# A change to a kernel

A Trainium2 kernel in Tile. Each change is traced through the code before it is run; then its result is given, and at the end why.

## The inputs

From the reference program:

~~~python
D_MODEL = 1024
BATCH = 1
SEQ = 2048
DEPTH = 1
HEAD_DIM = 64
SSM_WIDTH = 3 * D_MODEL // 8
FFT_WIDTH = D_MODEL // 4
ATT_WIDTH = D_MODEL - SSM_WIDTH - FFT_WIDTH
SSM_GROUP = 16
SSM_GROUPS = SSM_WIDTH // SSM_GROUP
SSM_STATE = 64
FFT_HEADS = FFT_WIDTH // HEAD_DIM
N_Q_HEADS = ATT_WIDTH // HEAD_DIM
N_KV_HEADS = 2
GQA_GROUP = N_Q_HEADS // N_KV_HEADS
KV_WIDTH = N_KV_HEADS * HEAD_DIM
IN_WIDTH = SSM_WIDTH + FFT_WIDTH + ATT_WIDTH + 2 * KV_WIDTH
WINDOW = 128
BLOCK = 128
KV_SPAN = 3 * BLOCK
D_FF = ((8 * D_MODEL // 3 + 255) // 256) * 256
DT_MIN = 1e-3
DT_MAX = 1e-1
RMS_EPS = 1e-6
NEG_INF = -1e30
kernel_name = 'hybrid_s5_fnet_swa_convffn_encoder'
_drawn_inputs = setup_inputs
def setup_inputs(seed: int = 0) -> dict:
    key = jax.random.key(seed)
    ks = iter(jax.random.split(key, 32))
    nrm = lambda shape, scale: scale * jax.random.normal(next(ks), shape, jnp.float32)
    L, D, G, P = DEPTH, D_MODEL, SSM_GROUPS, SSM_STATE
    lam_im_base = jnp.pi * jnp.arange(P, dtype=jnp.float32)
    return {
        'x': nrm((BATCH, SEQ, D), 1.0),
        'c': nrm((BATCH, D), 1.0),
        'w_ada': nrm((L, D, 6 * D), 0.5 * D ** -0.5),
        'b_ada': nrm((L, 6 * D), 0.01),
        'g_pre_mix': 1.0 + nrm((L, D), 0.05),
        'g_post_mix': 1.0 + nrm((L, D), 0.05),
        'g_pre_ffn': 1.0 + nrm((L, D), 0.05),
        'g_post_ffn': 1.0 + nrm((L, D), 0.05),
        'w_in': nrm((L, D, IN_WIDTH), D ** -0.5),
        'lam_re': -0.5 + nrm((L, 2, G, P), 0.01),
        'lam_im': lam_im_base + nrm((L, 2, G, P), 0.01),
        'log_dt': jax.random.uniform(next(ks), (L, 2, G), jnp.float32,
                                     minval=math.log(DT_MIN), maxval=math.log(DT_MAX)),
        'b_re': nrm((L, 2, G, P, SSM_GROUP), (2 * SSM_GROUP) ** -0.5),
        'b_im': nrm((L, 2, G, P, SSM_GROUP), (2 * SSM_GROUP) ** -0.5),
        'c_re': nrm((L, G, SSM_GROUP, P), (2 * P) ** -0.5),
        'c_im': nrm((L, G, SSM_GROUP, P), (2 * P) ** -0.5),
        'd_skip': nrm((L, SSM_WIDTH), 1.0),
        'w_glu': nrm((L, SSM_WIDTH, SSM_WIDTH), SSM_WIDTH ** -0.5),
        'w_fft': nrm((L, FFT_HEADS, HEAD_DIM, HEAD_DIM), HEAD_DIM ** -0.5),
        'sink': nrm((L, N_Q_HEADS), 1.0),
        'w_out': nrm((L, D, D), D ** -0.5),
        'w_up': nrm((L, D, 2 * D_FF), D ** -0.5),
        'conv_w': nrm((L, 3, 2 * D_FF), 3 ** -0.5),
        'conv_b': nrm((L, 2 * D_FF), 0.01),
        'w_down': nrm((L, D_FF, D), D_FF ** -0.5),
    }
def setup_inputs(seed=0):
    import zlib
    import numpy as np
    out = dict(_drawn_inputs(seed))
    spreads = {}
    factors = {'b_ada': 3.643,
     'g_post_ffn': 2.819,
     'lam_re': 64.0,
     'log_dt': 24.76,
     'b_re': 22.984,
     'b_im': 23.968,
     'conv_b': 8.0,
     'lam_im': 8.0,
     'c_re': 8.0,
     'c_im': 8.0}
    for name, (base, spread) in spreads.items():
        noise = np.random.default_rng([zlib.crc32(name.encode()), seed]).standard_normal(out[name].shape)
        drawn = base * np.exp(spread * noise) if base else spread * noise
        out[name] = __import__('jax').numpy.asarray(drawn.astype(out[name].dtype))
    for name, factor in factors.items():
        out[name] = (out[name] * factor).astype(out[name].dtype)
    return out
~~~

## The kernel

This version passes the check below. Parts that the changes do not touch are left out, as marked.

~~~python
import math
from contextlib import ExitStack
import numpy as np
import concourse.bass as bass
import concourse.tile as tile
from concourse import mybir
F32 = mybir.dt.float32
F16 = mybir.dt.float16
I32 = mybir.dt.int32
AF = mybir.ActivationFunctionType
ALU = mybir.AluOpType
X = mybir.AxisListType.X
P = 128
T = 2048
KD = 8
NFF = 22
UB = 1028
SW = 256.0
SA = 16.0
ISC = 1.0 / (SW * SA)
DELTA = 8e-6
LOG2E = 1.4426950408889634
MAGIC = 12582912.0
# ... lines 24 to 28 left out
PI_SAFE = 3.1415925
SIN_C = [(-1.0) ** k / math.factorial(2 * k + 1) for k in range(6, 0, -1)]
COS_C = [(-1.0) ** k / math.factorial(2 * k) for k in range(7, 0, -1)]
EXP_C = [1.0 / 5040, 1.0 / 720, 1.0 / 120, 1.0 / 24, 1.0 / 6, 0.5, 1.0]
HI, LO = 0, 1
class Fut:
    def __init__(self):
        self.t, self.val, self.done = 0.0, None, False
    def set(self, t, val=None):
        self.t, self.val, self.done = t, val, True
class Sem:
    def __init__(self, n):
        self.free = [0.0] * n
    def give(self, t, n=1):
        self.free += [t] * n
        self.free.sort()
class Sched:
    def __init__(self):
        self.clk = {}
        self.procs = []
        self.fresh = []
        self.seq = 0
    def spawn(self, gen, prio=0):
        self.seq += 1
        p = [prio, self.seq, gen, None, True]
        self.fresh.append(p)
# ... lines 55 to 72 left out
    def run(self):
        while True:
            moved = True
            while moved:
                moved = False
                while self.fresh:
                    p = self.fresh.pop(0)
                    if self._advance(p, None):
                        self.procs.append(p)
                        self.procs.sort(key=lambda q: (q[0], q[1]))
                    moved = True
                for p in list(self.procs):
                    r = p[3]
                    if r[0] == "w" and r[1].done:
                        val = r[1].t
                    elif r[0] == "acq" and len(r[1].free) >= r[2] + (r[3] if len(r) > 3 else 0):
                        n = r[2]
                        val = r[1].free[n - 1]
# ... lines 91 to 99 left out
            for p in self.procs:
# ... lines 101 to 103 left out
                st = max(self.clk.get(r[0], 0.0), r[2])
                if best is None or st < best[0] - 1e-9:
                    best = (st, p)
            assert best is not None, ("emission is stuck", [(p[1], p[2].__qualname__, p[3]) for p in self.procs])
            st, p = best
            r = p[3]
# ... lines 110 to 112 left out
def cols(ap):
    n = 1
    for d in ap.shape[1:]:
        n *= d
    return n
class Builder:
    UNITS = 48
    PTAGS = {"z": 3, "s": 4, "m": 1}
    LAT = 0.12
    ATT_SLACK = (0.0, 10.0)
    NORM_SLACK = 2.0
    def __init__(self, tc, ctx, A, O):
        self.tc, self.nc, self.A, self.O = tc, tc.nc, A, O
        nc = self.nc
        self.V, self.S, self.G, self.PE, self.SP = nc.vector, nc.scalar, nc.gpsimd, nc.tensor, nc.sync
        self.n = 0
        self.cpool = ctx.enter_context(tc.tile_pool(name="cst", bufs=1))
        self.pool = ctx.enter_context(tc.tile_pool(name="main", bufs=1))
        self.psum = ctx.enter_context(tc.tile_pool(name="ps", bufs=1, space=bass.MemoryType.PSUM))
        self.dram = ctx.enter_context(tc.tile_pool(name="dr", bufs=1, space=bass.MemoryType.DRAM))
        self.sc = Sched()
        self.bank = {k: Sem(n) for k, n in self.PTAGS.items()}
    def nm(self, s):
        self.n += 1
        return f"{s}_{self.n}"
    def u(self, shape, dt=F32):
        full = UB * 4 // (2 if dt == F16 else 4)
        cnt = int(np.prod(shape))
        assert cnt <= full, (shape, dt)
        t = self.pool.tile([P, full], dt, tag="u", name=self.nm("u"), bufs=self.UNITS)
        return self.shape(t[:, :cnt], shape)
    @staticmethod
    def shape(v, shape):
        names = "abcde"[:len(shape)]
        if len(shape) == 1:
            return v
        return v.rearrange(f"p ({' '.join(names)}) -> p {' '.join(names)}", **dict(zip(names, shape)))
    def ps(self, tag):
        return self.psum.tile([P, 512], F32, tag="p" + tag, name=self.nm("ps" + tag), bufs=self.PTAGS[tag])
    def const(self, shape, dt=F32, name="c"):
        return self.cpool.tile(list(shape), dt, name=self.nm(name))
    def dt(self, shape, dt):
        return self.dram.tile(list(shape), dt, name=self.nm("d"))
    def dma(self, t, out, in_, rows=None):
        nbytes = out.shape[0] * cols(out) * (2 if out.dtype == F16 else 4)
        t = yield ("Q", max(0.5, nbytes / 340e3), t)
        self.SP.dma_start(out, in_)
        return t + 2.0
    def act(self, t, out, in_, func, **kw):
        t = yield ("A", 0.2 + 0.00084 * cols(out), t)
        self.S.activation(out, in_, func, **kw)
        return t + self.LAT
    def tt(self, t, out, a, b, op, eng="V"):
        t = yield (eng, 0.07 + (0.00105 if eng == "V" else 0.0022) * cols(out), t)
        (self.V if eng == "V" else self.G).tensor_tensor(out, a, b, op)
        return t + self.LAT
    def ts(self, t, out, a, s1, s2, op0, op1=None, eng="V"):
        t = yield (eng, 0.12 + (0.0008 if eng == "V" else 0.001) * cols(out), t)
        e = self.V if eng == "V" else self.G
        if op1 is None:
            e.tensor_scalar(out, a, s1, s2, op0)
        else:
            e.tensor_scalar(out, a, s1, s2, op0, op1)
        return t + self.LAT
    def stt(self, t, out, a, s, b, op0, op1):
        t = yield ("V", 0.13 + 0.00105 * cols(out), t)
        self.V.scalar_tensor_tensor(out, a, s, b, op0, op1)
        return t + self.LAT
    def cast(self, t, out, a, eng="G"):
        if eng == "G":
            return self.ts(t, out, a, 1.0, 1.0, ALU.mult, ALU.mult, eng="G")
        return self.act(t, out, a, AF.Copy)
    def scan(self, t, out, d0, d1):
        t = yield ("V", 0.1 + 0.00105 * cols(out), t)
        self.V.tensor_tensor_scan(out, d0, d1, 0.0, ALU.mult, ALU.add)
        return t + self.LAT
    def mset(self, t, out, v, eng="V"):
        t = yield (eng, 0.06 + 0.0003 * cols(out), t)
        (self.V if eng == "V" else self.G).memset(out, v)
        return t + self.LAT
    def mm(self, t, ops):
        c = 0.0
        for o, a, b, _, _ in ops:
            n = cols(o)
            c += max(0.426, 0.001676 * n) if a.dtype == F32 else max(0.056, 0.000422 * n)
        t = yield ("PE", c, t)
        for o, a, b, st, sp in ops:
            self.PE.matmul(o, a, b, start=st, stop=sp)
        return t + self.LAT
    def mm3(self, t, out, w, rhs, first=True, last=True):
        (wh, wl), (rh, rl) = w, rhs
        return self.mm(t, [(out, wh, rh, first, False), (out, wl, rh, False, False), (out, wh, rl, False, last)])
    def wstream(self, items, q, lead, raw):
        for (src, n), f in zip(items, q):
            t = yield ("acq", lead, 1)
            tr = yield ("acq", raw, 1)
            wf = self.u([n, P])
            w = self.u([2, n, P], F16)
            t = yield from self.dma(max(t, tr), wf, src.rearrange("p (k m) -> p k m", k=n))
            t = yield from self.act(t, w[:, HI], wf, AF.Copy, scale=SW)
            t = yield from self.stt(t, w[:, LO], wf, SW, w[:, HI], ALU.mult, ALU.subtract)
            raw.give(t)
            f.set(t, w)
    def weights(self, items, lead, raw=2, prio=0):
        q = [Fut() for _ in items]
        ls = Sem(lead)
        self.sc.spawn(self.wstream(items, q, ls, Sem(raw)), prio)
        return q, ls
    def rnorm(self, t, ssq, cn, r, s, slack=0.0):
        tb = yield ("acq", self.bank["m"], 1)
        p = self.ps("m")[:, :cn]
        t = yield from self.mm(max(t + slack, tb), [(p, self.ones, ssq, True, True)])
        t = yield from self.act(t, r, p, AF.Abs_reciprocal_sqrt)
        t = yield from self.act(t, s, r, AF.Square)
        t = yield from self.stt(t, s, p, -0.5, s, ALU.mult, ALU.mult)
        self.bank["m"].give(t)
        t = yield from self.stt(t, r, s, 1.5, r, ALU.add, ALU.mult)
        return t
    def mod_scale(self, slots):
        A = self.A
        self.a1 = self.const([P, 8])
        g16, b1 = self.const([P, 8]), self.const([P, 8])
        one, row = self.const([1, 1]), self.const([1, 512])
        yield from self.mset(0, one, 1.0)
        t = yield ("w", self.f_cst)
        yield from self.ts(t, g16, self.gains[:, 0], SA, None, ALU.mult)
        t0 = yield from self.ts(t, b1, self.bada[:, 8:16], 1.0, None, ALU.add)
        for h in range(2):
            o = slice(4 * h, 4 * h + 4)
            ws = []
            for q in range(4):
                ta = yield ("acq", slots, 1)
                w = self.u([2, 512])
                ta = yield from self.dma(ta, w, A["w_ada0"][h, q].rearrange("p (a b) -> p a b", a=2))
                ws.append((w, ta))
            self.f_ml[h].set(ta)
            tb = yield ("acq", self.bank["s"], 2)
            ps, pc = self.ps("s"), self.ps("s")
            t = max(t0, tb)
            for q, (w, ta) in enumerate(ws):
                t = yield from self.mm(max(t, ta), [(ps[0:1], self.ccol[:, 2 * q + j:2 * q + j + 1], w[:, j],
                                                     q == 0 and j == 0, q == 3 and j == 1) for j in range(2)])
                slots.give(t)
            t = yield from self.act(t, row, ps[0:1], AF.Copy)
            t = yield from self.mm(t, [(pc[:, j:j + 1], row[:, j * P:(j + 1) * P], one, True, True)
                                       for j in range(4)])
            t = yield from self.tt(t, self.a1[:, o], pc[:, 0:4], b1[:, o], ALU.add)
            self.bank["s"].give(t, 2)
            t = yield from self.tt(t, self.a1[:, o], self.a1[:, o], g16[:, o], ALU.mult)
            self.f_a1[h].set(t)
    def mod_shift(self, slots):
        A = self.A
        self.s1, mod = self.const([P, 8]), self.const([P, 8])
        yield ("w", self.f_ml[0])
        self.crep = self.u([1024])
        tc_ = yield from self.dma(0, self.crep, A["c"].to_broadcast([P, 1024]))
        for k in range(8):
            if k == 4:
                yield ("w", self.f_ml[1])
            t = yield ("acq", slots, 1)
            w = self.u([1024])
            t = yield from self.dma(t, w, A["w_ada"][k])
            t = yield ("V", 1.2, max(t, tc_))
            self.V.tensor_tensor_reduce(out=w, in0=w, in1=self.crep, op0=ALU.mult, op1=ALU.add, scale=1.0, scalar=0.0,
                                        accum_out=mod[:, k:k + 1])
            slots.give(t)
            o = slice(k, k + 1)
            t = yield from self.ts(t, self.s1[:, o], mod[:, o], self.bada[:, o], SA, ALU.add, ALU.mult)
            ta = yield ("w", self.f_a1[k // 4])
            self.f_as[k].set(max(t, ta))
    def setup(self):
        A = self.A
# ... lines 285 to 295 left out
    def mod_rest(self):
        A, V = self.A, self.V
        mod = self.const([P, 32])
        yield ("w", self.f_as[7])
        for j in range(32):
            w = self.u([1024])
            t = yield from self.dma(0, w, A["w_ada"][8 + j])
            t = yield ("V", 1.2, t)
            V.tensor_tensor_reduce(out=w, in0=w, in1=self.crep, op0=ALU.mult, op1=ALU.add, scale=1.0, scalar=0.0,
                                   accum_out=mod[:, j:j + 1])
        self.gm, self.a2, self.s2, self.gf = (self.const([P, 8]) for _ in range(4))
        t = yield from self.tt(t, mod, mod, self.bada[:, 16:48], ALU.add)
        yield from self.tt(t, self.gm, mod[:, 0:8], self.gains[:, 1], ALU.mult)
        yield from self.tt(t, self.gf, mod[:, 24:32], self.gains[:, 3], ALU.mult)
        yield from self.ts(t, self.s2, mod[:, 8:16], SA, None, ALU.mult)
        t1 = yield from self.ts(t, self.a2, mod[:, 16:24], 1.0, SA, ALU.add, ALU.mult)
        t = yield from self.tt(t1, self.a2, self.a2, self.gains[:, 2], ALU.mult)
        self.f_modr.set(t)
    def affine_split(self, t, x, r, a, b, hi, lo):
        t = yield from self.stt(t, x, x, a, r, ALU.mult, ALU.mult)
        t = yield from self.act(t, hi, x, AF.Identity, bias=b)
        t = yield from self.stt(t, lo, x, b, hi, ALU.add, ALU.subtract)
        return t
    def affine_split2(self, t, x, r, a, b, hi, lo):
        t = yield from self.tt(t, x, x, r, ALU.mult, eng="G")
        t = yield from self.act(t, hi, x, AF.Identity, scale=a, bias=b)
        t = yield from self.act(t, x, x, AF.Identity, scale=a, bias=b)
        t = yield from self.tt(t, lo, x, hi, ALU.subtract)
        return t
    def norm_x(self, c, slots):
        t0 = yield ("acq", slots, 1)
        if c:
            yield ("w", self.f_as[7])
        xs, tx = [], []
        for q in range(4):
            x = self.u([2, 512])
            tx.append((yield from self.dma(t0, x, self.A["x"][:, 2 * q:2 * q + 2, c * 512:(c + 1) * 512])))
            xs.append(x)
        acc = None
        for q in range(4):
            sq = self.u([2, 512])
            t = yield from self.act(tx[q], sq, xs[q], AF.Square)
            if acc is None:
                acc = sq
            else:
                t = yield from self.tt(t, acc, acc, sq, ALU.add, eng="G" if c and q < 3 else "V")
        t = yield from self.stt(t, acc[:, 0], acc[:, 0], DELTA, acc[:, 1], ALU.add, ALU.add)
        rt = self.u([2, 512])
        tr = yield from self.rnorm(t, acc[:, 0], 512, rt[:, 0], rt[:, 1])
        h = self.h[c] = [[self.u([4, 512], F16) for _ in range(2)] for _ in range(2)]
        for q in range(4):
            for k in (2 * q, 2 * q + 1):
                ta = yield ("w", self.f_as[k])
                ta = yield from (self.affine_split2 if k % 2 else self.affine_split)(
                    max(tr, ta), xs[q][:, k % 2], rt[:, 0], self.a1[:, k:k + 1], self.s1[:, k:k + 1],
                    h[HI][k // 4][:, k % 4], h[LO][k // 4][:, k % 4])
                self.f_h[k][c].set(ta)
        slots.give(ta)
    def hk(self, k, c, sl=slice(None)):
        return tuple(self.h[c][x][k // 4][:, k % 4, sl] for x in range(2))
    def ztile(self, w, tw, c, spare=0):
        t = yield ("acq", self.bank["z"], 1, spare)
        ps = self.ps("z")
        t = max(t, tw)
        for k in range(8):
            th = yield ("w", self.f_h[k][c])
            t = yield from self.mm3(max(t, th), ps, (w[:, HI, k], w[:, LO, k]), self.hk(k, c), k == 0, k == 7)
        return ps, t
    def u_evac(self, t, us, ps, m, c, done):
        t = yield from self.act(t, us[:, :, (c % 2) * 64:(c % 2) * 64 + 64], ps.rearrange("p (k t) -> p t k", t=8),
                                AF.Copy, scale=ISC)
        self.bank["z"].give(t)
        if c % 2 == 1:
            k0 = (c // 2) * 128
            for g in range(8):
                t1 = yield from self.dma(t, self.ud[:, m * 8 + g, k0:k0 + 128].rearrange("(t c) k -> c t k", c=16),
                                         us[16 * g:16 * g + 16])
            if c == 3:
                done.set(t1)
    def zstream(self):
        A = self.A
        order = [0, 1, 2, 9, 5, 6, 7, 8, 3, 4, 6, 7, 8]
        wall, lead = self.weights([(A["w_in"][m], 8) for m in order], 3, 1)
        wq = dict(zip(order[:10], wall))
        self.ud = self.dt([P, 24, 256], F32)
        self.f_ud = [Fut() for _ in range(3)]
        uw = []
        for m in range(3):
            t = yield ("w", wq[m])
            uw.append(wq[m].val)
        for c in range(4):
            if c % 2 == 0:
                us = [self.u([8, P]) for _ in range(3)]
            if c == 0:
                tb = yield ("acq", self.bank["z"], 3)
                pss = [self.ps("z") for _ in range(3)]
                for k in range(8):
                    th = yield ("w", self.f_h[k][0])
                    for m in range(3):
                        t = yield from self.mm3(max(th, tb), pss[m], (uw[m][:, HI, k], uw[m][:, LO, k]),
                                                self.hk(k, 0), k == 0, k == 7)
                for m in range(3):
                    self.sc.spawn(self.u_evac(t, us[m], pss[m], m, c, self.f_ud[m]))
            else:
                for m in range(3):
                    ps, t = yield from self.ztile(uw[m], 0, c)
                    self.sc.spawn(self.u_evac(t, us[m], ps, m, c, self.f_ud[m]))
        lead.give(t, 3)
        self.vd = self.dt([P, 2, 16, P], F16)
        t = yield ("w", wq[9])
        w = wq[9].val
        vn = [self.u([16, P], F16) for _ in range(2)]
        for i in range(0, 16, 4):
            t = yield ("acq", self.bank["z"], 1)
            ps = self.ps("z")
            t = max(t, wq[9].t)
            for j in range(4):
                o = ps[:, j * P:(j + 1) * P]
                tk = slice(j * P, (j + 1) * P)
                for k in range(8):
                    t = yield from self.mm3(t, o, self.hk(k, i // 4, tk), (w[:, HI, k], w[:, LO, k]), k == 0, k == 7)
            self.sc.spawn(self.hl_evac(t, ps.rearrange("p (a b) -> p a b", a=4), vn[HI][:, i:i + 4],
                                       vn[LO][:, i:i + 4], SA * ISC, self.f_v[i // 4]))
        lead.give(t)
        self.sc.spawn(self.store2(self.f_v, vn, [self.vd[:, x] for x in range(2)], self.f_vd))
        self.qd, self.kd = self.dt([3, P, 2, T], F16), self.dt([2, 2, 64, T], F16)
        yield ("w", wq[5])
        st, fs = [self.u([T], F16) for _ in range(2)], [Fut() for _ in range(4)]
        for c in range(4):
            ps, t = yield from self.ztile(wq[5].val, wq[5].t, c)
            sl = slice(c * 512, (c + 1) * 512)
            self.sc.spawn(self.hl_evac(t, ps, st[HI][:, sl], st[LO][:, sl], SA * ISC, fs[c]))
        lead.give(t)
        self.sc.spawn(self.store2(fs, st, [self.kd[j].rearrange("a p t -> (a p) t") for j in range(2)], self.f_k))
        for m in range(3):
            t = yield from self.q_tile(m, wq[6 + m], 0)
            lead.give(t)
        for m in (3, 4):
            yield ("w", wq[m])
            w = wq[m].val
            st = [self.u([1024]) for _ in range(2)]
            fs = [Fut() for _ in range(4)]
            for c in range(4):
                ps, t = yield from self.ztile(w, wq[m].t, c)
                self.sc.spawn(self.f_evac(t, ps, st[c // 2][:, (c % 2) * 512:(c % 2) * 512 + 512], fs[c]))
            lead.give(t)
            self.sc.spawn(self.fold(fs, st, self.f_fold[m - 3]))
        self.sc.spawn(self.zrest(wall[10:], lead), 3)
    def zrest(self, wq, lead):
        for c in range(1, 4):
            for m in range(3):
                t = yield from self.q_tile(m, wq[m], c)
                if c == 3:
                    lead.give(t)
        self.f_z.set(t)
    def q_tile(self, m, wf, c):
        yield ("w", wf)
        st, f = self.u([2, 512], F16), Fut()
        ps, t = yield from self.ztile(wf.val, wf.t, c, 2 if c else 0)
        self.sc.spawn(self.hl_evac(t, ps, st[:, HI], st[:, LO], SA * ISC / 8, f), 2)
        self.sc.spawn(self.store2([f], [st], [self.qd[m, :, :, c * 512:(c + 1) * 512]], self.f_qc[c][m]), 2)
        return t
    def hl_evac(self, t, ps, hi, lo, sc, done, tag="z"):
        t = yield from self.act(t, hi, ps, AF.Copy, scale=sc)
        t = yield from self.stt(t, lo, ps, sc, hi, ALU.mult, ALU.subtract)
        self.bank[tag].give(t)
        done.set(t)
    def store2(self, fs, src, dst, done):
        for f in fs:
            yield ("w", f)
        t = max(f.t for f in fs)
        for s, d in zip(src, dst):
            t1 = yield from self.dma(t, d, s)
        done.set(t1)
    def exp48(self, t, out, x, s, ti, m1=None):
# ... lines 471 to 483 left out
        t = yield from self.stt(t, out, a, 1.0, ti.bitcast(F32), ALU.add, ALU.mult)
        if m1 is not None:
            t = yield from self.ts(t, n, ti.bitcast(F32), -1.0, None, ALU.add)
            t = yield from self.tt(t, a, a, ti.bitcast(F32), ALU.mult)
            t = yield from self.tt(t, m1, a, n, ALU.add)
        return t
    def poly(self, t, out, z, cs):
        t = yield from self.ts(t, out, z, cs[0], None, ALU.mult)
        for c in cs[1:]:
            t = yield from self.stt(t, out, out, c, z, ALU.add, ALU.mult)
        return t
    def cmul(self, t, cr, ci, ar, ai, br, bi, s, eng="V"):
        t = yield from self.tt(t, s, ai, bi, ALU.mult, eng)
        t = yield from self.tt(t, cr, ar, br, ALU.mult, eng)
        t = yield from self.tt(t, cr, cr, s, ALU.subtract, eng)
        t = yield from self.tt(t, s, ai, br, ALU.mult, eng)
        t = yield from self.tt(t, ci, ar, bi, ALU.mult, eng)
        t = yield from self.tt(t, ci, ci, s, ALU.add, eng)
        return t
    def s5_consts(self):
        A = self.A
        M, ADD, SUB = ALU.mult, ALU.add, ALU.subtract
# ... lines 506 to 518 left out
        dt, nr, qr, qi, inv, t0, t1 = (sn[:, i] for i in range(7))
        tw = sn[:, 7:11]
        PR, PI = self.pw[:, 0], self.pw[:, 1]
        c48 = slice(0, 48)
        t = yield from self.exp48(t, dt, ldt, (x0[:, c48], x1[:, c48], x2[:, c48]), smi[:, c48], t0)
        def steps(t, v):
            t = yield from self.tt(t, rr[:, c48], v, dt, M)
            for i, f in ((1, 8.0), (2, 128.0)):
                t = yield from self.ts(t, rr[:, 48 * i:48 * i + 48], rr[:, c48], f, None, M)
            return t
# ... lines 529 to 547 left out
        ends, twp = [], self.u([2, 8, 48])
        for i, tc_, ts_, eng in ((1, t1c, t1s, "V"), (2, t2c, t2s, "G")):
            ends.append(Fut())
            self.sc.spawn(self.phasors(t, tc_, ts_, i, rc, rs, mag, twp[:, i - 1], eng, ends[-1]), 1)
        yield from self.mset(0, PR[:, 0], 1.0)
        yield from self.mset(0, PI[:, 0], 0.0)
# ... lines 554 to 589 left out
        for l, n in ((1, 1), (2, 2), (4, 4)):
            o, i = slice(l + 1, l + 1 + n), slice(1, 1 + n)
            t = yield from self.cmul(t, PR[:, o], PI[:, o], PR[:, i], PI[:, i],
                                     PR[:, l:l + 1].to_broadcast([P, n, 48]),
                                     PI[:, l:l + 1].to_broadcast([P, n, 48]), tw[:, :n])
        t = max(t, tg)
        for f in ends:
            t = max(t, (yield ("w", f)))
        for ts_ in (t1s, t2s):
            t = yield from self.ts(t, ts_, ts_, self.sgn, -1.0, M, M)
        t = yield from self.ts(t, cc[:, 0], cc[:, 0], self.sgn, -1.0, M, M)
        self.t1c, self.t1s, self.t2c, self.t2s = tabs
# ... lines 602 to 604 left out
    def phasors(self, t, tc_, ts_, i, rc, rs, mag, tw8, eng, done):
        M = ALU.mult
        yield from self.mset(0, tc_[:, 0], 1.0)
        yield from self.mset(0, ts_[:, 0], 0.0)
        t = yield from self.ts(t, tc_[:, 1], rc[:, 48 * i:48 * i + 48], 1.0, None, M)
        t = yield from self.ts(t, ts_[:, 1], rs[:, 48 * i:48 * i + 48], 1.0, None, M)
        t = yield from self.ts(t, self.rho[:, i - 1], mag[:, 48 * i:48 * i + 48], 1.0, None, M)
        for l, n in ((1, 1), (2, 2), (4, 4), (8, 7)):
# ... lines 613 to 617 left out
    def s5_prep(self, slots):
        V, S, PE = self.V, self.S, self.PE
        t0 = yield ("w", self.f_s5c)
        for b in range(12):
# ... lines 622 to 624 left out
            PR, PI = self.pw[:, 0], self.pw[:, 1]
# ... lines 626 to 631 left out
            def dsel(tab, d, js):
                v = tab[:, js, 4 * b + d:4 * b + 4:2].rearrange("p j g -> p g j")
                return v.unsqueeze(3).to_broadcast([P, 2, v.shape[2], 16])
            def bsel(tab, d, n):
                return tab[:, 4 * b + d:4 * b + 4:2, :].unsqueeze(2).to_broadcast([P, 2, n, 16])
            def csel(tab, n):
                return tab[:, g0:g0 + 2, :].unsqueeze(2).to_broadcast([P, 2, n, 16])
# ... lines 639 to 695 left out
    def s5_chain(self):
        PE = self.PE
# ... lines 698 to 701 left out
        M, ADD, SUB = ALU.mult, ALU.add, ALU.subtract
        while True:
# ... lines 704 to 711 left out
            XA, XB = self.ps("s"), self.ps("s")
# ... lines 713 to 763 left out
    def f_evac(self, t, ps, dst, done):
        t = yield from self.act(t, dst, ps, AF.Copy, scale=SA * ISC)
        self.bank["z"].give(t)
        done.set(t)
    def fold(self, fs, st, done):
        for f in fs:
            yield ("w", f)
        t = max(f.t for f in fs)
        lo_, hi_ = st
        rev = hi_[:, 1023:0:-1]
        fe, fo, d = self.u([2, 1028], F16), self.u([2, 1028], F16), self.u([1025])
        t1 = yield from self.tt(t, d[:, 1:1024], lo_[:, 1:1024], rev, ALU.subtract)
        yield from self.mset(t, d[:, 0:1], 0.0)
        t = yield from self.tt(t1, lo_[:, 1:1024], lo_[:, 1:1024], rev, ALU.add)
        for src, dst, tt_ in ((d[:, :1024], fo, t1), (lo_, fe, t)):
            t = yield from self.cast(tt_, dst[:, HI, :1024], src)
            t = yield from self.tt(t, dst[:, LO, :1024], src, dst[:, HI, :1024], ALU.subtract)
        t = yield from self.act(t, fe[:, HI, 1024:1025], hi_[:, 0:1], AF.Copy)
        t = yield from self.tt(t, fe[:, LO, 1024:1025], hi_[:, 0:1], fe[:, HI, 1024:1025], ALU.subtract)
        done.set(t, (fe, fo))
    def fft_w(self):
        A = self.A
# ... lines 786 to 807 left out
    def dft_stream(self, q, lead):
        yield ("w", self.f_yd[11])
        yield ("w", self.f_fold[1])
        for j, f in enumerate(q):
            t0 = yield ("acq", lead, 1)
            tb = [self.u([4, 512], F16) for _ in range(2)]
            for x in range(2):
                t = yield from self.dma(t0, tb[x], self.A["dft"][j // 2, j % 2, x].rearrange("p (a b) -> p a b", a=4))
            f.set(t, tb)
# ... lines 817 to 837 left out
        tb = yield ("acq", self.bank["z"], 1)
# ... lines 839 to 846 left out
    def fft(self):
        NS = 16.0 / (SW * SA * 8.0 * math.sqrt(2048.0))
        q, lead = [Fut() for _ in range(4)], Sem(2)
# ... lines 850 to 858 left out
        tb = yield ("acq", self.bank["m"], 1)
# ... lines 860 to 890 left out
        sp = self.const([P, 4], name="spec")
# ... lines 892 to 895 left out
    def dft_evac(self, t, ps, e, par, NS, te, m):
        if par == 0:
            t = yield from self.act(t, e[:, 0], ps, AF.Copy, scale=NS)
        else:
            t = yield from self.stt(max(t, te[m]), e[:, 1], ps, -NS, e[:, 0], ALU.mult, ALU.add)
            t = yield from self.stt(t, e[:, 0], ps, NS, e[:, 0], ALU.mult, ALU.add)
        te[m] = t
        self.bank["z"].give(t)
    def fft_out(self, t, m, ev, sp):
# ... lines 905 to 907 left out
        ADD, SUB = ALU.add, ALU.subtract
# ... lines 909 to 921 left out
    def glu(self):
        A = self.A
        yield ("w", self.f_yd[8])
        wq, lead = self.weights([(A["w_glu"][m], 3) for m in range(3)], 2, 1)
# ... lines 926 to 962 left out
    def glu_out(self, t, ps, i, ys, yo, done):
        sg = self.u([512])
        t = yield from self.act(t, sg, ps, AF.Sigmoid, scale=ISC)
        self.bank["z"].give(t)
        src = ys[i // 2][:, 2 * (i % 2):2 * (i % 2) + 2].rearrange("p a b -> p (a b)")
        t = yield from self.stt(t, sg, src, SA, sg, ALU.mult, ALU.mult)
        v = sg.rearrange("p (t k) -> p k t", t=2)
        oh, ol = (yo[x].rearrange("p (k t) -> p k t", t=8)[:, :, 2 * i:2 * i + 2] for x in range(2))
        t = yield from self.cast(t, oh, v)
        t = yield from self.tt(t, ol, v, oh, ALU.subtract)
        done.set(t)
    def att_setup(self):
        deps = self.f_qc[0] + [self.f_k, self.f_vd]
        for f in deps + [self.f_yssm[1]]:
            yield ("w", f)
        A = self.A
        self.bias = [self.u([2, 384]) for _ in range(3)]
        self.sink = self.const([P, 6])
        t = yield from self.dma(0, self.sink, A["sink"])
        yield from self.ts(t, self.sink, self.sink, 256.0, None, ALU.mult)
        for i in range(3):
            t = yield from self.dma(0, self.bias[i], A["bias"][:, 2 * i:2 * i + 2])
        self.f_att.set(max([t] + [f.t for f in deps]))
    def att(self, worker):
        V, PE, SP = self.V, self.PE, self.SP
        for hb in range(8):
# ... lines 989 to 996 left out
            if worker == 0:
# ... lines 998 to 1002 left out
                Q, K, VV = self.u([6, 256], F16), self.u([2, 2, 512], F16), self.u([2, 4, P], F16)
# ... lines 1004 to 1017 left out
            Q, K, VV = self.f_q[hb].val
# ... lines 1019 to 1023 left out
            st = self.cpool.tile([P, 6, 6], F32, tag="soft", name=self.nm("st"), bufs=4)
# ... lines 1025 to 1087 left out
    def presplit(self):
        self.wod = self.dt([8, P, 2048], F16)
        wq, lead = self.weights([(self.A["w_out"][m], 8) for m in range(8)], 1, 1)
        for m in range(8):
            t = yield ("w", wq[m])
            t = yield from self.dma(t, self.wod[m], wq[m].val.rearrange("p a b c -> p (a b c)"))
            lead.give(t)
        self.f_wod.set(t)
    def wo_stream(self, q, lead):
        yield ("w", self.f_wod)
        yield ("w", self.f_yssm[2])
        for f in q:
            t = yield ("acq", lead, 1)
            w = self.u([2, 8, P], F16)
            t = yield from self.dma(max(t, self.f_wod.t), w.rearrange("p a b c -> p (a b c)"), self.wod[q.index(f) % 8])
            f.set(t, w)
    def proj(self):
# ... lines 1105 to 1107 left out
        lead = Sem(3)
        self.sc.spawn(self.wo_stream(q, lead))
        tail = Sem(1)
        for c in range(4):
# ... lines 1112 to 1124 left out
            def rhs(k):
                if k < 5:
                    return yc[k // 2][:, k % 2, HI], yc[k // 2][:, k % 2, LO]
                return self.yatt[c][HI][:, k - 5], self.yatt[c][LO][:, k - 5]
# ... lines 1129 to 1141 left out
            self.sc.spawn(self.post(c, fs, ys, acc, tail))
    def proj_evac(self, t, ps, y, acc, m, fs):
        t1 = yield from self.act(t, y, ps, AF.Copy, scale=ISC)
        tp = 0.0
        if m:
            tp = yield ("w", fs[m - 1])
        t = yield from self.act(max(t, tp), acc[:, min(m, 1)], ps, AF.Square, scale=ISC)
        self.bank["z"].give(t)
        if m == 0:
            t = yield from self.ts(t, acc[:, 0], acc[:, 0], DELTA, None, ALU.add)
        else:
            t = yield from self.tt(t, acc[:, 0], acc[:, 0], acc[:, 1], ALU.add)
        fs[m].set(max(t, t1))
    def post(self, c, fs, ys, acc, tail):
        A = self.A
        sl = slice(c * 512, (c + 1) * 512)
        yield ("w", self.f_modr)
        xs, tx = [], []
        def load(q):
            x = self.u([2, 512])
            tx.append((yield from self.dma(0, x, A["x"][:, 2 * q:2 * q + 2, sl])))
            xs.append(x)
# ... lines 1164 to 1169 left out
        acc = self.u([2, 512])
# ... lines 1171 to 1198 left out
    PIECES = ((0, 1), (1, 1), (2, 2))
    def ffn(self):
        A = self.A
# ... lines 1202 to 1205 left out
        for _ in self.PIECES:
            items += [(A["w_up"][i, s], 8) for i in range(NFF) for s in range(2)]
            items += [(A["w_down"][m][:, 1024 * j:1024 * j + n * P], n) for m in range(8) for j, n in ((0, 8), (1, 8), (2, 6))]
        wq, lead = self.weights(items, 6, 2)
        wq = iter(wq)
        self.bi = 0
        for c0, nc_ in self.PIECES:
# ... lines 1213 to 1215 left out
            else:
                h2 = []
                for c in range(c0, c0 + nc_):
                    th = yield ("w", self.f_h2[c])
                    t_ = [[self.u([4, 512], F16) for _ in range(2)] for _ in range(2)]
                    for x in range(2):
                        for j in range(2):
                            th = yield from self.dma(self.f_h2[c].t, t_[x][j],
                                                     self.h2d[x][:, 4 * j:4 * j + 4, (c - 1) * 512:c * 512])
                    h2.append(t_)
            gs = [Fut() for _ in range(NFF)]
            gt = []
            pairs = Sem(4 - nc_)
            for i in range(NFF):
# ... lines 1230 to 1237 left out
                for s in range(2):
                    f = next(wq)
                    tw = yield ("w", f)
                    w = f.val
                    for q in range(nc_):
                        tag = self.next_bank(nc_)
                        tb = yield ("acq", self.bank[tag], 1)
                        ps = self.ps(tag)
                        t = max(tb, tw, th)
                        for k in range(8):
                            t = yield from self.mm3(t, ps, (w[:, HI, k], w[:, LO, k]),
                                                    (h2[q][HI][k // 4][:, k % 4], h2[q][LO][k // 4][:, k % 4]),
                                                    k == 0, k == 7)
                        bk.append((t, tag, ps))
                    lead.give(t)
                self.sc.spawn(self.ffn_act(c0, nc_, i, bk, g, gs[i], pairs))
            yield from self.ffn_down(c0, nc_, gs, wq, lead)
    def next_bank(self, nc_):
        self.bi += 1
        return "s" if nc_ == 1 else "zszszss"[self.bi % 7]
    @staticmethod
    def piece(c0, nc_):
        t0 = max(512 * c0 - 1, 0)
        t1 = 512 * (c0 + nc_) - 1
        return t0, (T if t1 == T - 1 else t1) - t0
    def ffn_act(self, c0, nc_, i, bk, g, done, pairs):
        NT = self.piece(c0, nc_)[1]
# ... lines 1265 to 1267 left out
        for s in range(2):
# ... lines 1269 to 1271 left out
            else:
                U = self.u([UB])
# ... lines 1274 to 1292 left out
            t = yield from self.stt(t, c[:, :NT], U[:, 2:2 + NT], cw[:, ch, 2:3], c[:, :NT], ALU.mult, ALU.add)
            tt_.append(c)
            tms.append(t)
        gl = tt_[0][:, :NT]
        t = yield from self.act(tms[0], gl, gl, AF.Gelu_apprx_tanh)
# ... lines 1298 to 1302 left out
    def ffn_down(self, c0, nc_, gs, wq, lead):
        NT = self.piece(c0, nc_)[1]
# ... lines 1305 to 1307 left out
        for m in range(8):
            w = []
            tw = 0.0
            for j in range(3):
                f = next(wq)
                t = yield ("w", f)
                tw = max(tw, t)
                w.append(f.val)
            if nc_ == 2:
                y, sq = self.u([UB]), self.u([UB])
            else:
                if m % 2 == 0:
                    y2 = self.u([2, 514])
                y, sq = y2[:, m % 2], self.u([514])
            ys.append(y)
            bk = []
            for q0, qn in chunks:
                tag = self.next_bank(nc_)
                tb = yield ("acq", self.bank[tag], 1)
                ps = self.ps(tag)
                t = max(tb, tw)
                for k in range(NFF):
                    yield ("w", gs[k])
                    g = gs[k].val
                    t = yield from self.mm3(max(t, gs[k].t), ps[:, :qn],
                                            (w[k // 8][:, HI, k % 8], w[k // 8][:, LO, k % 8]),
                                            (g[:, HI, q0:q0 + qn], g[:, LO, q0:q0 + qn]), k == 0, k == NFF - 1)
                bk.append((t, tag, ps, q0, qn))
            lead.give(t, 3)
            self.sc.spawn(self.down_evac(bk, y, sq, ssq, m, fs))
        self.sc.spawn(self.ffn_out(c0, nc_, chunks, fs, ys, ssq))
    def down_evac(self, bk, y, sq, ssq, m, fs):
        tp = 0.0
        if m:
            tp = yield ("w", fs[m - 1])
        for t, tag, ps, c0, cn in bk:
            o = slice(c0, c0 + cn)
            yield from self.act(t, y[:, o], ps[:, :cn], AF.Copy, scale=ISC)
            t = yield from self.act(t, sq[:, o], ps[:, :cn], AF.Square, scale=ISC)
            self.bank[tag].give(t)
            if m == 0:
                t = yield from self.ts(t, ssq[:, o], sq[:, o], DELTA, None, ALU.add)
            else:
                t = yield from self.tt(max(t, tp), ssq[:, o], ssq[:, o], sq[:, o], ALU.add)
        fs[m].set(t)
    def ffn_out(self, c0, nc_, chunks, fs, ys, ssq):
# ... lines 1354 to 1359 left out
        for m in range(8):
            x1 = self.u([UB])
            tx = yield from self.dma(0, x1[:, :NT], self.x1d[:, m, t0:t0 + NT])
            y = ys[m]
            t = yield from self.tt(tr, y[:, :NT], y[:, :NT], rr[:, :NT], ALU.mult)
            t = yield from self.stt(max(t, tx), y[:, :NT], y[:, :NT], self.gf[:, m:m + 1], x1[:, :NT],
                                    ALU.mult, ALU.add)
            yield from self.dma(t, self.O["out"][m * P:(m + 1) * P, t0:t0 + NT], y[:, :NT])
    def build(self):
        F = lambda n: [Fut() for _ in range(n)]
        self.f_par = Fut()
        self.f_cst, self.f_as, self.f_ml, self.f_a1 = Fut(), F(8), F(2), F(2)
        self.h = {}
        self.f_h = [F(4) for _ in range(8)]
        self.f_v, self.f_fold, self.f_yfft, self.f_yssm = F(4), F(2), F(2), F(3)
        self.f_qc = [F(3) for _ in range(4)]
        self.f_k = Fut()
        self.f_vd, self.f_z, self.f_s5c, self.f_s5q, self.f_cw, self.f_att, self.f_modr, self.f_wod = F(8)
        self.f_yd, self.f_q, self.f_ya, self.f_h2 = F(12), F(8), F(16), F(4)
        self.s5q, self.s5end, self.yatt = [], False, {}
        sp = self.sc.spawn
        sp(self.setup())
        xslots = Sem(3)
        sp(self.norm_x(0, xslots))
        adas = Sem(12)
        sp(self.mod_scale(adas))
        sp(self.mod_shift(adas))
        for c in range(1, 4):
            sp(self.norm_x(c, xslots))
        sp(self.s5_consts(), 1)
        sp(self.s5_prep(Sem(3)), 1)
        for _ in range(3):
            sp(self.s5_chain(), 1)
        sp(self.zstream(), 2)
        sp(self.mod_rest(), 4)
        sp(self.late(), 3)
        self.sc.run()
    def late(self):
        sp = self.sc.spawn
        yield ("w", self.f_ud[2])
        sp(self.presplit(), 4)
        sp(self.fft_w(), 4)
        sp(self.fft(), 2)
        sp(self.glu(), 2)
        sp(self.att_setup(), 1)
        self.ycd = self.dt([P, 5, 2, T], F16)
        sp(self.att(0), 1)
        sp(self.att(1), 1)
        sp(self.proj(), 2)
        sp(self.ffn(), 3)
def _tables():
    t = np.arange(P)
# ... lines 1412 to 1427 left out
        tt = 2 * (128 * np.arange(4)[None, :] + t[:, None]) + par
# ... lines 1429 to 1438 left out
    alt = (SW * np.where(n % 2 == 0, 1.0, -1.0)).astype(np.float16)[None, :]
    return dict(bias=bias, ident=ident, perm=perm, sgn=sgn, cd=cd, dft=dft.reshape(2, 2, 2, P, 2048), spc=spc, alt=alt)
def _layout(i):
    c = np.ascontiguousarray
# ... lines 1443 to 1452 left out
    kt = lambda w, m: c(w.reshape(w.shape[0] // P, P, m, P).transpose(2, 1, 0, 3)).reshape(m, P, -1)
    w = a["w_in"][0]
    heads = lambda base: [np.concatenate([np.arange(base + 64 * h, base + 64 * h + 64) for h in (j, j + 3)]) for j in range(3)]
    cols = np.concatenate([np.arange(640), np.arange(1024, 1152)] + heads(640) + [np.arange(1152, 1280)])
    o["w_in"] = kt(w[:, cols], 10)
    rows = np.concatenate([np.arange(640)] + heads(640))
    o["w_out"] = kt(a["w_out"][0][rows], 8)
# ... lines 1460 to 1478 left out
def _program(arrs):
    import concourse.bacc as bacc
    nc = bacc.Bacc("TRN2", target_bir_lowering=False, num_devices=1)
    A = {k: nc.dram_tensor(k, v.shape, mybir.dt.from_np(v.dtype), kind="ExternalInput").ap() for k, v in arrs.items()}
    O = {"out": nc.dram_tensor("out", (1024, T), F32, kind="ExternalOutput").ap()}
    with tile.TileContext(nc) as tc:
        with ExitStack() as ctx:
            Builder(tc, ctx, A, O).build()
    if not nc.is_finalized():
        nc.finalize()
    return nc
def kernel(**inputs):
    from concourse.bass_utils import run_bass_kernel_spmd
    arrs = {**_layout(inputs), **_tables()}
    nc = _program(arrs)
    res = run_bass_kernel_spmd(nc, [arrs], core_ids=[0])
    out = np.asarray(res.results[0]["out"])
    return np.ascontiguousarray(out.T).reshape(1, T, 1024)
~~~

## The check

Each version is built for the chip and then run in the instruction-level simulator with its race detector on. The run must end, and the outputs must be finite and agree with the reference within bounds. A version can fail by a data race, a semaphore race, a deadlock, NaN or inf, wrong values, a read of memory that it has not written, or a refusal by the build. The simulator fills memory that was never written with NaN and refuses most reads of bytes that still belong to an earlier tile. Tile gives a tile its slot at its first write; tiles of one tag take their slots in the order in which the code first writes them, while other ready work may be reordered; a deadlock over slots is found when the kernel is built.

## Change 1, to the kernel above

~~~diff
--- before.py
+++ after.py
@@ -246,8 +246,8 @@
                 ta = yield from self.dma(ta, w, A["w_ada0"][h, q].rearrange("p (a b) -> p a b", a=2))
                 ws.append((w, ta))
             self.f_ml[h].set(ta)
-            tb = yield ("acq", self.bank["s"], 2)
-            ps, pc = self.ps("s"), self.ps("s")
+            tb = yield ("acq", self.bank["z"], 2)
+            ps, pc = self.ps("z"), self.ps("z")
             t = max(t0, tb)
             for q, (w, ta) in enumerate(ws):
                 t = yield from self.mm(max(t, ta), [(ps[0:1], self.ccol[:, 2 * q + j:2 * q + j + 1], w[:, j],
@@ -257,7 +257,7 @@
             t = yield from self.mm(t, [(pc[:, j:j + 1], row[:, j * P:(j + 1) * P], one, True, True)
                                        for j in range(4)])
             t = yield from self.tt(t, self.a1[:, o], pc[:, 0:4], b1[:, o], ALU.add)
-            self.bank["s"].give(t, 2)
+            self.bank["z"].give(t, 2)
             t = yield from self.tt(t, self.a1[:, o], self.a1[:, o], g16[:, o], ALU.mult)
             self.f_a1[h].set(t)
     def mod_shift(self, slots):
@@ -331,14 +331,14 @@
             x = self.u([2, 512])
             tx.append((yield from self.dma(t0, x, self.A["x"][:, 2 * q:2 * q + 2, c * 512:(c + 1) * 512])))
             xs.append(x)
-        acc = None
+        sq, ts_ = [], []
         for q in range(4):
-            sq = self.u([2, 512])
-            t = yield from self.act(tx[q], sq, xs[q], AF.Square)
-            if acc is None:
-                acc = sq
-            else:
-                t = yield from self.tt(t, acc, acc, sq, ALU.add, eng="G" if c and q < 3 else "V")
+            sq.append(self.u([2, 512]))
+            t = yield from self.act(tx[q], sq[q], xs[q], AF.Square)
+            if q % 2:
+                ts_.append((yield from self.tt(t, sq[q - 1], sq[q - 1], sq[q], ALU.add, eng="G" if c and q == 1 else "V")))
+        acc = sq[0]
+        t = yield from self.tt(max(ts_), acc, acc, sq[2], ALU.add)
         t = yield from self.stt(t, acc[:, 0], acc[:, 0], DELTA, acc[:, 1], ALU.add, ALU.add)
         rt = self.u([2, 512])
         tr = yield from self.rnorm(t, acc[:, 0], 512, rt[:, 0], rt[:, 1])
@@ -353,9 +353,9 @@
         slots.give(ta)
     def hk(self, k, c, sl=slice(None)):
         return tuple(self.h[c][x][k // 4][:, k % 4, sl] for x in range(2))
-    def ztile(self, w, tw, c, spare=0):
-        t = yield ("acq", self.bank["z"], 1, spare)
-        ps = self.ps("z")
+    def ztile(self, w, tw, c, spare=0, tag="z"):
+        t = yield ("acq", self.bank[tag], 1, spare)
+        ps = self.ps(tag)
         t = max(t, tw)
         for k in range(8):
             th = yield ("w", self.f_h[k][c])
@@ -364,7 +364,7 @@
     def u_evac(self, t, us, ps, m, c, done):
         t = yield from self.act(t, us[:, :, (c % 2) * 64:(c % 2) * 64 + 64], ps.rearrange("p (k t) -> p t k", t=8),
                                 AF.Copy, scale=ISC)
-        self.bank["z"].give(t)
+        self.bank["s"].give(t)
         if c % 2 == 1:
             k0 = (c // 2) * 128
             for g in range(8):
@@ -372,11 +372,8 @@
                                          us[16 * g:16 * g + 16])
             if c == 3:
                 done.set(t1)
-    def zstream(self):
-        A = self.A
-        order = [0, 1, 2, 9, 5, 6, 7, 8, 3, 4, 6, 7, 8]
-        wall, lead = self.weights([(A["w_in"][m], 8) for m in order], 3, 1)
-        wq = dict(zip(order[:10], wall))
+    def ustream(self):
+        wq, lead = self.weights([(self.A["w_in"][m], 8) for m in range(3)], 3, 1)
         self.ud = self.dt([P, 24, 256], F32)
         self.f_ud = [Fut() for _ in range(3)]
         uw = []
@@ -387,8 +384,8 @@
             if c % 2 == 0:
                 us = [self.u([8, P]) for _ in range(3)]
             if c == 0:
-                tb = yield ("acq", self.bank["z"], 3)
-                pss = [self.ps("z") for _ in range(3)]
+                tb = yield ("acq", self.bank["s"], 3)
+                pss = [self.ps("s") for _ in range(3)]
                 for k in range(8):
                     th = yield ("w", self.f_h[k][0])
                     for m in range(3):
@@ -398,9 +395,14 @@
                     self.sc.spawn(self.u_evac(t, us[m], pss[m], m, c, self.f_ud[m]))
             else:
                 for m in range(3):
-                    ps, t = yield from self.ztile(uw[m], 0, c)
+                    ps, t = yield from self.ztile(uw[m], 0, c, tag="s")
                     self.sc.spawn(self.u_evac(t, us[m], ps, m, c, self.f_ud[m]))
-        lead.give(t, 3)
+    def zstream(self):
+        A = self.A
+        yield ("w", self.f_h[7][0])
+        order = [9, 5, 6, 7, 8, 3, 4, 6, 7, 8]
+        wall, lead = self.weights([(A["w_in"][m], 8) for m in order], 3, 1)
+        wq = dict(zip(order[:7], wall))
         self.vd = self.dt([P, 2, 16, P], F16)
         t = yield ("w", wq[9])
         w = wq[9].val
@@ -413,7 +415,8 @@
                 o = ps[:, j * P:(j + 1) * P]
                 tk = slice(j * P, (j + 1) * P)
                 for k in range(8):
-                    t = yield from self.mm3(t, o, self.hk(k, i // 4, tk), (w[:, HI, k], w[:, LO, k]), k == 0, k == 7)
+                    th = yield ("w", self.f_h[k][i // 4])
+                    t = yield from self.mm3(max(t, th), o, self.hk(k, i // 4, tk), (w[:, HI, k], w[:, LO, k]), k == 0, k == 7)
             self.sc.spawn(self.hl_evac(t, ps.rearrange("p (a b) -> p a b", a=4), vn[HI][:, i:i + 4],
                                        vn[LO][:, i:i + 4], SA * ISC, self.f_v[i // 4]))
         lead.give(t)
@@ -440,7 +443,7 @@
                 self.sc.spawn(self.f_evac(t, ps, st[c // 2][:, (c % 2) * 512:(c % 2) * 512 + 512], fs[c]))
             lead.give(t)
             self.sc.spawn(self.fold(fs, st, self.f_fold[m - 3]))
-        self.sc.spawn(self.zrest(wall[10:], lead), 3)
+        self.sc.spawn(self.zrest(wall[7:], lead), 3)
     def zrest(self, wq, lead):
         for c in range(1, 4):
             for m in range(3):
@@ -1390,6 +1393,7 @@
         sp(self.s5_prep(Sem(3)), 1)
         for _ in range(3):
             sp(self.s5_chain(), 1)
+        sp(self.ustream(), 1)
         sp(self.zstream(), 2)
         sp(self.mod_rest(), 4)
         sp(self.late(), 3)
~~~

### Trace

1. Hunks in order.
- `mod_scale`: `ps`, `pc` and their acquire move from tag "ps" (4 slots) to tag "pz" (3 slots); the give follows.
- `norm_x`: the chain of three adds becomes a tree over four live `sq` tiles of tag "u".
- `ztile`: new `tag` argument, default "z".
- `u_evac`: gives to `bank["s"]`.
- New `ustream`: own weight stream for `w_in[0..2]`, banks of tag "ps"; `lead.give(t, 3)` removed.
- `zstream`: begins with `yield ("w", self.f_h[7][0])`, order `[9, 5, 6, 7, 8, 3, 4, 6, 7, 8]`, own weight stream.
- V loop: waits on `f_h[k][i // 4]` per k.
- `zrest(wall[7:], lead)`.
- `build`: `sp(self.ustream(), 1)`.

2. `mod_scale` on "z". Each h takes 2 of 3 tokens and returns 2 after `tt(... self.a1[:, o], pc[:, 0:4] ...)`. Can `zstream` hold "z" first and starve it? `zstream` waits for `f_h[7][0]`, which needs `f_as[7]`, set after `yield ("w", self.f_a1[k // 4])` with k = 7, so `f_a1[1]`, which is set after the second give. Both trips of `mod_scale` are emitted before `zstream` takes a bank. The other printed "z" users are `zrest`, which `zstream` itself spawns at its end, and those spawned from `late`, behind `f_ud[2]`, later still. Trip h=0 takes two slots, trip h=1 the third and one released by h=0's last read. `ps` and `pc` remain separate tiles with `start=True` on their first matmuls.

3. Tree sum, c=0. q=0: square into `sq[0]`. q=1: square `sq[1]`, then `sq[0] += sq[1]` on V. q=2: square `sq[2]`. q=3: `sq[2] += sq[3]` on V. Then `acc = sq[0]`, `acc += sq[2]`. All four squares are counted once. For c=1..3 the first add runs on GpSimd, with SBUF operands only; the final V add reads `sq[0]` after it through Tile's dependency. All operands are [128, 2, 512] fp32 from partition 0, and every element is written by its Square before being read. The time passed at q=1 ignores `sq[0]`'s finish, which only shapes emission; the write of `sq[0]` is emitted earlier in the same generator. Only the order of fp32 additions differs.

4. `ustream` on "s". c=0 takes 3 of 4 tokens, and three `u_evac` give 3 back to "s". c=1..3 take one per m with `tag="s"` and give one each: 12 taken, 12 given. `ustream` acquires its 3 before waiting on `f_h[k][0]`. Does that block the producer of `f_h`? `mod_scale` was the "s" user on that path and now uses "z"; `rnorm` uses "m". The cycle that holding "s" would have closed is removed by hunk 1.

5. `s5_chain` also takes "ps" tiles (`XA, XB = self.ps("s"), self.ps("s")`); its acquire lines and those of `s5_prep` are left out. What the printed lines show: `ustream` never waits on an S5 future, and for c>0 each `u_evac` returns its token without any wait. `ustream` holds at most 3 while waiting on `f_h[·][0]`, a path free of "s". A chain holding tokens while it waits for `f_ud` would be a cycle, but no printed line does so.

6. Names. `late` reads `self.f_ud[2]` at its first advance; `f_ud` is not created in `build`. It was set in `zstream` before that generator's first yield; it is now set in `ustream` before `yield ("w", wq[m])`. `run` pops `self.fresh` in spawn order: ..., `s5_chain`×3, `ustream`, `zstream`, `mod_rest`, `late`. `ustream` stands where the assignment stood relative to `late` and to the S5 processes. `self.vd`, `self.qd`, `self.kd` are now set after `f_h[7][0]`; their readers in `att` follow `att_setup`, which waits on `f_k`, `f_vd` and `f_qc[0]`, all set by `store2` after those names exist.

7. Weights. In `ustream`, `lead = Sem(3)` serves exactly three items, so the dropped give starves nothing; `raw` returns after each. In `zstream`, `dict(zip(order[:7], wall))` maps 9, 5, 6, 7, 8, 3, 4 to `wall[0..6]`, and `wall[7:]` is 6, 7, 8 for `zrest`. Lead count: 3 at start, gives after 9, 5, three q tiles, 3 and 4 make 7 more, 10 items in all. Item 7 needs the give after item 4, item 9 the give after item 6 (m=4), which precedes the `zrest` spawn. The stream always advances.

8. Waits lost by the split. The V loop formerly relied on the u loop having waited on every `f_h[k][c]`. `self.hk(k, i // 4, tk)` looks up `self.h[c]`; the new `th = yield ("w", self.f_h[k][i // 4])` comes before it for i = 0, 4, 8, 12, c = 0..3. K, Q and F tiles wait inside `ztile`. At i=4 the V loop holds one "z" token while waiting for `f_h[0][1]`; `norm_x(1)` needs only "m" and an x slot. Within one bank the four groups j=0..3 run one after another, each complete before the next `start`; the Trainium skill's page "PSUM — Partial Sum Buffer" states that such a first matmul clears bits and leaves data, so finished columns survive.

9. "z" among concurrent users. `late` may now start `fft_w`, `fft`, `glu` while `zstream` is still in its body. `fft` is fed by `f_fold`, whose `ztile` needs "z"; the lines where `fft` and `glu` acquire are left out. The same overlap existed in kind, since `f_ud[2]` was set just after the u loop, with V, K, Q and F still to come; now `zstream` is further along at that point, which lessens the exposure.

10. Pool "u", 48 slots. A slot is taken at first write, in code order, and freed after the last reader. Old start-up peak while `norm_x(3)` runs: h tiles 16, x up to 12 over three x slots, squares 2 to 3 with `rt`, u weights 3 plus 1 raw, `us` 3 to 6, `crep` 1, S5 tables. New additions from `f_h[7][0]` on: up to 3 weights and 1 raw, `vn` 2, and about one more live square per `norm_x`. Does a first write wait for a slot whose release lies behind it? Long-lived at that time: h 16, `uw` 3, `us` 3 to 6, z weights 3, `vn` 2, `crep` 1, x 4 to 8, giving 32 to 39, plus S5 tiles whose count is left out. The `adas` tiles of `mod_scale` and `mod_shift` are consumed by `f_as[7]`, before the new stream starts, so their up to 12 slots are free by then. Later, `uw` and `us` die while `zstream` is ahead of its old position. The total cannot be formed exactly; the long-lived printed part fits under 48. SBUF and PSUM sizes are unchanged (3+4+1 banks).

11. Weighing. Token counts balance, indices map correctly, the sum is the same, and no new operand is illegal. The riskiest new access is the V matmul's read of `self.hk(k, i // 4, tk)`, closed by `th = yield ("w", self.f_h[k][i // 4])`. The remaining possible fault is a slot deadlock on tag "u" or on "s" shared with `s5_chain`, which the printed lines do not show. The forecast is a pass.

Verdict before the run: it passes the check (chance of passing: 66 in 100).

### Result

The version passed the check.

## Why change 1 passed

A near version read memory that it had not written, or went out of bounds:

~~~text
RuntimeError: Attempt to read data for sbuf tensor u_112_516 (id: 104) accessed memory that's potentially conflicting with
  - u_39_115 (line 142, 
~~~

From that version to this one:

~~~diff
--- before.py
+++ after.py
@@ -416,5 +416,6 @@
                 tk = slice(j * P, (j + 1) * P)
                 for k in range(8):
-                    t = yield from self.mm3(t, o, self.hk(k, i // 4, tk), (w[:, HI, k], w[:, LO, k]), k == 0, k == 7)
+                    th = yield ("w", self.f_h[k][i // 4])
+                    t = yield from self.mm3(max(t, th), o, self.hk(k, i // 4, tk), (w[:, HI, k], w[:, LO, k]), k == 0, k == 7)
             self.sc.spawn(self.hl_evac(t, ps.rearrange("p (a b) -> p a b", a=4), vn[HI][:, i:i + 4],
                                        vn[LO][:, i:i + 4], SA * ISC, self.f_v[i // 4]))
~~~

The easiest break was the V loop of `zstream`. In the kernel before the change it needed no wait of its own: the u loop ran first in the same generator and had executed `yield ("w", self.f_h[k][c])` for all 8 × 4 pairs. The change moves that loop into `ustream`, so only `yield ("w", self.f_h[7][0])` precedes the V loop as a wait on an `f_h` future, and it covers c=0 alone.

The rule comes from the code and the message: the generators fix the order in which instructions are traced, and a matmul traced before the write of its operand has no write to depend on. `norm_x` creates `self.h[c]` before `affine_split` or `affine_split2` writes `h[HI]` and `h[LO]`, so `self.hk(k, i // 4, tk)` can return a tile that exists but is unwritten. The added `th = yield ("w", self.f_h[k][i // 4])` holds each `mm3` back until `self.f_h[k][c].set(ta)`, which follows those writes.

The near version lacks that line, and its run stops on a read of `u_112_516` whose bytes conflict with `u_39_115`. The message does not name the instruction; `u_112_516` is likely an `h` tile for i = 4, 8 or 12, read while its slot of tag "u" still held the earlier tile. The chip was not run.

The trace in hindsight. Step 8 decided it: it listed the waits that left with the u loop and closed the V matmul's read with `th = yield ("w", self.f_h[k][i // 4])`; step 11 ranked that access riskiest. Step 7 counts the items of `order` from 0: item 6 is m=4, whose give serves item 9, the last. That give precedes the `zrest` spawn, so the step's conclusion stands.

Steps 5, 9 and 10 rested on left-out lines: the acquires in `s5_chain`, `s5_prep`, `fft` and `glu`, and the count of S5 tiles of tag "u". Step 6 rested on the left-out `_advance` and `att`. Step 9's remark that `zstream` is further along when `late` starts was a guess about emission order. The pass settles the open doubts: the build found no slot deadlock on "u" or on the "s" banks.

To carry over. When a generator that emits instructions is split in two, list every future the moved part waited on, and check that each read left behind waits on the future set after its own operand's write. A tile that already exists by name may not have been written yet.
